# A change to a kernel

A Trainium2 kernel in raw Bass. Each change is traced through the code before it is run; then its result is given, and at the end why.

## The inputs

From the reference program:

~~~python
D_MODEL = 1024
BATCH = 1
SEQ = 256
DEPTH = 2
D_MIX = 2 * D_MODEL
SSD_WIDTH = D_MIX // 2
SSD_HEAD_DIM = 64
SSD_HEADS = SSD_WIDTH // SSD_HEAD_DIM
SSD_GROUPS = 2
SSD_STATE = 64
SSD_CONV = 4
SSD_CHUNK = 128
D_XBC = SSD_WIDTH + 2 * SSD_GROUPS * SSD_STATE
D_SSD_IN = SSD_WIDTH + D_XBC + SSD_HEADS
MLSTM_WIDTH = D_MIX // 4
MLSTM_HEAD_DIM = 128
MLSTM_HEADS = MLSTM_WIDTH // MLSTM_HEAD_DIM
MLSTM_CONV = 4
MLSTM_CHUNK = 128
D_MLSTM_IN = 2 * MLSTM_WIDTH + 2 * MLSTM_HEADS
RWKV_WIDTH = D_MIX // 4
RWKV_HEAD_DIM = 64
RWKV_HEADS = RWKV_WIDTH // RWKV_HEAD_DIM
RWKV_DECAY_RANK = 64
RWKV_AAA_RANK = 64
RWKV_GATE_RANK = 128
D_RWKV_IN = 3 * RWKV_WIDTH + RWKV_DECAY_RANK + RWKV_AAA_RANK + RWKV_GATE_RANK
D_IN = D_SSD_IN + D_MLSTM_IN + D_RWKV_IN
D_FF = 2816
FFN_HALF = 0.5
EPS = 1e-6
RWKV_GN_EPS = 64e-5
_first_inputs = first_inputs
_narrow_inputs = first_inputs
CTX_LEN = 256
GRID_W = 64
N_MIXERS = 2
FFN_DIM = 2816
N_FOURIER_GROUPS = 4
RET_HEADS = 4
N_MOD = 9
def setup_inputs(seed=0):
    out = dict(first_inputs(seed))
    for name, value in second_inputs(seed + 1).items():
        if name != "x":
            out[name + "_2"] = value
    return out
def setup_inputs(seed=0):
    import zlib
    import numpy as np
    out = dict(_drawn_inputs(seed))
    spreads = {}
    factors = {'ctx_2': 7.327,
     'c_ctx_2': 6.366,
     'ada_b_2': 8.0,
     'norm_g_2': 8.0,
     'final_g_2': 7.871,
     'four_b_2': 64.0,
     'ret_decay_2': 7.111}
    for name, (base, spread) in spreads.items():
        noise = np.random.default_rng([zlib.crc32(name.encode()), seed]).standard_normal(out[name].shape)
        drawn = base * np.exp(spread * noise) if base else spread * noise
        out[name] = jnp.asarray(drawn.astype(out[name].dtype))
    for name, factor in factors.items():
        out[name] = (out[name] * factor).astype(out[name].dtype)
    return out
~~~

## The kernel

This version passes the check below. Parts that the changes do not touch are left out, as marked.

~~~python
from contextlib import ExitStack
import numpy as np
import concourse.bass as bass
from concourse import mybir
F32 = mybir.dt.float32
F32R = mybir.dt.float32r
ALU = mybir.AluOpType
ACT = mybir.ActivationFunctionType
AX = mybir.AxisListType.X
P = 128
DECAY = float(np.exp(-0.5))
COLS1 = [("n1", 8), ("nm", 8), ("n2", 8), ("cw", 56), ("cb", 14), ("sn", 8), ("mn", 4), ("mu", 14),
         ("w0", 4), ("a0", 4), ("kk", 4), ("ka", 4), ("rk", 4), ("lw", 4), ("lb", 4)]
NCOL1 = sum(n for _, n in COLS1)
NCOLS = 2 * NCOL1 + 2 * 24 + 2 * 72 + 32
MASKS = ["ident", "tri", "ones", "negT", "neg", "bones", "l2", "l2t", "l4", "l8", "l16", "l32", "l64", "i2"]
RAW = 8
# ... lines 18 to 23 stand in the diff
        self.sem, self.n, self.at, self.counting = sem, 0, {}, True
class Part:
    def __init__(self, line, who):
        self.line, self.who = line, who
    def mark(self, *key):
        line = self.line
        line.n += 1
        if line.counting:
            line.at[(self.who, *key)] = line.at[(self.who, "end")] = line.n
        return line.sem, 1
    def __getitem__(self, key):
        key = (self.who, *key) if isinstance(key, tuple) else (self.who, key)
        return self.line.sem, self.line.at.get(key, 1) if self.line.counting else self.line.at[key]
    def ran(self):
        return (self.who, "end") in self.line.at
class Loads:
    def __init__(self, sem, count=1):
        self.sem, self.all = sem, (sem, 16 * count)
    def mark(self):
        return self.sem, 16
class Counting:
    def matmul(self, *a, **k):
        return self
    transpose = activation = tensor_tensor = tensor_scalar = scalar_tensor_tensor = tensor_copy = matmul
    tensor_reduce = reciprocal = memset = tensor_tensor_scan = dma_start = then_inc = matmul
class Engine:
    def __init__(self, eng, chained):
        self.eng, self.chained, self.seen, self.before = eng or Counting(), chained, {}, None
        self.counting = eng is None
    def wait_ge(self, sem, n):
        if n > self.seen.get(sem.name, 0):
            self.seen[sem.name] = n
            if not self.counting:
                self.eng.wait_ge(sem, n)
    def __call__(self):
        if self.chained and self.before:
            self.wait_ge(*self.before)
        return self.eng
    def mark(self, part, *key):
        inc = part.mark(*key)
        self.before = part.line.sem, part.line.n
        return inc
def mm(p, o, l, r, start=True, stop=True):
    return p().matmul(o, l, r, start=start, stop=stop, skip_group_check=True)
def mm3(p, o, wh, wl, xh, xl, start, stop):
    mm(p, o, wh, xh, start, False)
    mm(p, o, wh, xl, False, False)
    return mm(p, o, wl, xh, False, stop)
def bc(a, n):
    return a.unsqueeze(1).broadcast_to([a.shape[0], n, a.shape[1]])
def bl(a, n):
    return a.unsqueeze(2).broadcast_to([a.shape[0], a.shape[1], n])
def v256(b):
    return b[:, :].rearrange("p (a b) -> p a b", b=256)
def v128(b):
    return b[:, :].rearrange("p (a b) -> p a b", b=128)
def v64(b):
    return b[:, :].rearrange("p (a b) -> p a b", b=64)
def half(c):
    return slice((c % 2) * 256, (c % 2) * 256 + 256)
class Map:
    def __init__(self, nc, at, over=""):
        self.nc, self.at, self.name = nc, at, over
    def take(self, name, *shape, dt=F32):
        t = self.nc.alloc_sbuf_tensor_at(self.name + name, [P, *shape], dt, offset=self.at)
        self.at += (4 * int(np.prod(shape)) + 31) // 32 * 32
        assert self.at <= END
        return t[tuple(ALL for _ in range(len(shape) + 1))]
    def over(self, name):
        return Map(self.nc, self.at, self.name + name)
    def split(self, name, *shape):
        return self.take(name + "_h", *shape, dt=F32R), self.take(name + "_l", *shape, dt=F32R)
class Core:
    def __init__(self, nc, A, ctx):
        self.nc, self.A, self.ctx = nc, A, ctx
        self.lines, self.stages, self.order, self.opening = {}, {}, [], {}
        m = Map(nc, (nc.sbuf_base + LINE - 1) // LINE * LINE)
        at = [m.at + 8192 * i for i in range(5)] + [END - 8192 * (2 + i) for i in range(RAW - 5)]
        m.at = at[4] + 8192
        self.raw = [Map(nc, at[i]).take(f"raw{i}", 2048) for i in range(RAW)]
        self.far = at[3]
        self.lo = [Map(nc, at[i]).take(f"lo{i}", 2048, dt=F32R) for i in range(RAW)]
# ... lines 106 to 118 left out
        m.at = (m.at + LINE) // 256 * 256 + LINE
        self.free, self.end = m.at, END
        self.hi.append(Map(nc, m.at).take("hi2", 2048, dt=F32R))
# ... lines 122 to 132 left out
        self.xa = [self.xt[:, t, :] for t in range(2)]
# ... lines 134 to 142 left out
    def at(self, offset, name, *shape):
        return Map(self.nc, self.free + offset).take(name, *shape)
    def split(self, offset, name, *shape):
        return Map(self.nc, self.free + offset).split(name, *shape)
    def area(self, his=2):
        return Map(self.nc, self.free + (8192 if his == 3 else 0))
    def col(self, l, name, i=0, n=1):
        at = l * NCOL1
# ... lines 151 to 155 left out
    def plan(self):
# ... lines 157 to 159 left out
        for pos, name in enumerate(self.order):
# ... lines 161 to 180 left out
        for pos, name in enumerate(self.order):
            ends[name, self.phase[pos]] = pos
        first = 0
        for w, (s, n, r, width, pos) in enumerate(self.weights):
            if n == 0 and s.spare is not None:
                self.hi.append(s.spare)
                self.hislot.append((len(self.hi) - 1, None))
                self.early[next(i for i, n in enumerate(used) if n + 4 > w)].append(w)
# ... lines 189 to 200 left out
            if before is not None:
                t, _, _, _, free = self.weights[before]
                if self.phase[free] >= t.phases - t.tail:
                    free = ends[t.key, t.phases - 1]
                    if t is not s and free > first:
                        first = max(first, ends[s.key, 0])
                first = max(first, free)
                assert free < pos
                if free == first:
# ... lines 210 to 229 left out
        before = self.hislot[w][1]
# ... lines 231 to 240 left out
        for src, width, s, _, i, _, before in self.tiles:
# ... lines 242 to 252 left out
    def run(self, name, e, split=None):
        going = {}
        for pos, which in enumerate(self.order):
# ... lines 256 to 258 left out
            for w in self.early[pos] if split else ():
                split(e, w)
            next(going[which], None)
            for w in self.late[pos] if split else ():
                split(e, w)
class Stage:
    phases, his, places, since, tail, spare, his_first, near, hold = 1, 0, 0, (), 1, None, 0, 5, {}
    def __init__(self, K, kind, who, after=()):
        self.K, self.after, self.tiles, self.mine, self.last_of = K, after, {}, [], {}
# ... lines 268 to 283 left out
class Setup(Stage):
# ... lines 285 to 290 left out
        K, A = self.K, self.K.A
# ... lines 292 to 301 left out
        K, A = self.K, self.K.A
# ... lines 303 to 311 left out
    def vector(self, v):
        v().memset(self.K.st[:, 500:501], -0.5).then_inc(*v.mark(self.dv, "half"))
# ... lines 314 to 317 left out
    def gpsimd(self, g):
        g.wait_ge(*self.dv["half"])
# ... lines 320 to 334 left out
        K = self.K
# ... lines 336 to 350 left out
class Norm(Stage):
    idle = None
    def __init__(self, K, who, before, rows, hs, xs, o, scale, bias=None, mod=None, turn=None):
        super().__init__(K, "norm", who)
        self.before, self.rows, self.hs, self.scale, self.bias, self.mod = before, rows, hs, scale, bias, mod
        self.xs, self.o = xs, o
# ... lines 357 to 363 left out
        at = 2 * (j % 4) if len(self.rows) == 2 else 2 + 2 * (j % 3)
# ... lines 365 to 371 left out
    def tensor(self, p):
        K = self.K
# ... lines 374 to 379 left out
        p.wait_ge(*self.dv["xs", self.turn[-1]])
        for j, pair in enumerate(self.pairs):
            for m, (c, s) in enumerate(pair):
# ... lines 383 to 385 left out
                for t in range(2):
                    p.wait_ge(*(self.dv if c < 4 else self.ac)["xs", 2 * s + t])
                    x = p().transpose(b[:, t * 128:(t + 1) * 128], self.xs[:, 2 * s + t, c * 128:(c + 1) * 128], K.ident)
                x.then_inc(*p.mark(self.pe, "tr", j, m))
        yield
    def scalar(self, a):
        halves = [slice(0, 512), slice(512, 1024)]
        for i, t in enumerate(self.turn):
            for h, c in enumerate(halves):
                for s in self.before:
                    s.row(a, t, h)
                a().activation(self.xs[:, t, c], self.rows[t][:, c], ACT.Square, scale=1.0 / 32,
# ... lines 398 to 404 left out
        for j, pair in enumerate(self.pairs):
# ... lines 406 to 416 left out
            a().activation(self.hs[0][self.part(j)], self.out(j), ACT.Copy).then_inc(*a.mark(self.ac, "hi", j))
        yield
    def scaled_act(self, a, t):
        a.wait_ge(*self.po["r", t])
        a().activation(self.xs[:, t, 512:1024], self.rows[t][:, 512:1024], ACT.Copy,
                       scale=self.r[:, t:t + 1]).then_inc(*a.mark(self.ac, "xs", t))
    def scaled_dve(self, v, t):
        v.wait_ge(*self.po["r", t])
        v().tensor_scalar(self.xs[:, t, 0:512], self.rows[t][:, 0:512], self.r[:, t:t + 1], None,
                          ALU.mult).then_inc(*v.mark(self.dv, "xs", t))
    def vector(self, v):
        for i, t in enumerate(self.turn):
# ... lines 429 to 437 left out
        for j, pair in enumerate(self.pairs):
# ... lines 439 to 451 left out
        K, at = self.K, 8 * (3 * j + 1)
# ... lines 453 to 455 left out
    def low(self, v, j):
        v.wait_ge(*self.ac["hi", j])
        v().tensor_tensor(self.hs[1][self.part(j)], self.out(j), self.hs[0][self.part(j)].bitcast(F32),
# ... lines 459 to 474 left out
        K = self.K
# ... lines 476 to 490 left out
        K = self.K
# ... lines 492 to 511 left out
class Gated:
    def __init__(self, gates, rows, rot):
        self.gates, self.rows, self.rot = gates, rows, rot
    def vector(self, v, s, k, t, h, bank):
        c = slice(h * 512, (h + 1) * 512)
        o = self.rot[:, h, :]
        self.gates.done(v)
        v().tensor_tensor(o, bank[:, :], self.gates.gb[:, t // 2, c], ALU.mult).then_inc(*v.mark(s.dv, "out", k, t, h))
# ... lines 520 to 523 left out
class Half:
    gates = None
# ... lines 526 to 536 left out
class Ffn(Stage):
    def __init__(self, K, who, norm, finish, gu, down, parts, nt, rot, hf):
        super().__init__(K, "ffn", who)
        self.norm, self.finish, self.parts, self.nt = norm, finish, parts, nt
        self.his, self.places = (3, 8) if nt == 2 else (2, 7)
        self.rot, self.hf, self.tail, self.loads = rot, hf, nt, ()
        ph, j, n = 0, 0, 0
        self.groups, self.hold = [], {}
        for k, count in enumerate(parts):
# ... lines 546 to 565 left out
        at = 4 * (k % 2) + 2 * (j % 2)
# ... lines 567 to 573 left out
    def tensor(self, p):
        K, nt, N, hs, hf = self.K, self.nt, 128 * self.nt, self.norm.hs, self.hf
        self.enter(p)
        n, J = 0, 0
        for k, count in enumerate(self.parts):
            for j in range(count):
# ... lines 580 to 586 left out
                for h, o in enumerate(self.pair(k, J)):
                    for c in range(8):
                        if J == 0:
                            self.norm.ready(p, c)
                        x = mm3(p, o, wh[:, c, h, :], wl[:, c, h, :], hs[0][:, c, 0:N], hs[1][:, c, 0:N], c == 0, c == 7)
# ... lines 592 to 596 left out
            if k == 0 and self.finish.gates:
                p.wait_ge(*self.finish.gates.rows.ac["row"])
            for group in self.groups[k]:
# ... lines 600 to 605 left out
                for at, ((i, chunk), t) in enumerate(order):
# ... lines 607 to 612 left out
                    for h in range(2):
                        c = slice(h * 512, (h + 1) * 512)
                        x = mm3(p, self.back(k, t, h)[:, :], hf[0][:, j, rows], hf[1][:, j, rows], wh[:, c], wl[:, c],
# ... lines 616 to 627 left out
    def scalar(self, a):
        N = 128 * self.nt
# ... lines 630 to 633 left out
        for k, count in enumerate(self.parts):
            for j in range(count):
                s = self.rot[:, J % 3, :]
# ... lines 637 to 644 left out
                a().activation(self.hf[0][:, j, 0:N], s, ACT.Copy).then_inc(*a.mark(self.ac, "hi", J))
# ... lines 646 to 654 left out
    def vector(self, v):
        N = 128 * self.nt
        self.enter(v)
        J = 0
        for k, count in enumerate(self.parts):
            for j in range(count):
                s = self.rot[:, J % 3, :]
# ... lines 662 to 665 left out
                v().tensor_tensor(self.hf[1][:, j, 0:N], s, self.hf[0][:, j, 0:N].bitcast(F32),
# ... lines 667 to 678 left out
class RowNorm(Stage):
    phases = 2
    def __init__(self, K, who, before, gain, junk, src, result=None, ctx=None):
        super().__init__(K, "rows", who)
        self.before, self.gain, self.junk, self.src, self.result, self.ctx = before, gain, junk, src, result, ctx
# ... lines 684 to 692 left out
    def scalar(self, a):
        K = self.K
        for t in range(2):
            for h in range(2):
# ... lines 697 to 699 left out
                a().activation(self.junk[:, t, c], K.xa[t][:, c], ACT.Square, scale=1.0 / 32,
# ... lines 701 to 708 left out
    def vector(self, v):
        K = self.K
        v.wait_ge(*self.loaded.all)
        for t in range(2):
# ... lines 713 to 717 left out
            for h in range(2):
                c = slice(512 * h, 512 * h + 512)
                v().scalar_tensor_tensor(out=K.xa[t][:, c], in0=K.xa[t][:, c], scalar=r, in1=self.gain[:, c], op0=ALU.mult,
                                         op1=ALU.mult).then_inc(*v.mark(self.dv, "x", t, h))
            yield
    def store(self, sp):
        o = self.result.rearrange("o (t p) d -> t p (o d)", p=P)
        for t in range(2):
            for h in range(2):
                c = slice(512 * h, 512 * h + 512)
                sp.wait_ge(*self.dv["x", t, h])
                sp().dma_start(o[t][:, c], self.K.xa[t][:, c]).then_inc(*self.stored.mark())
        sp.wait_ge(*self.stored.all)
class Mixer:
    def __init__(self, K, l):
# ... lines 733 to 737 left out
        assert m.at == K.free + 10240
        self.hx = m.split(who + "hx", 8, 256)
        self.gl = m.take(who + "gl", 256)
        assert m.at == K.free + ROWS
        far = Map(K.nc, K.far)
# ... lines 743 to 746 left out
        self.ys = out.split("ys", 16, 256)
# ... lines 748 to 766 left out
        self.Xt = Map(K.nc, first).take(who + "Xt", 2, 1024)
        self.zt = Map(K.nc, first + 8192).take(who + "zt", 2, 1024)
        self.sw = Map(K.nc, first + 16384).take(who + "sw", 3, 4, 128)
        self.ot = Map(K.nc, first + 24576).take(who + "ot", 2, 512)
        rest = Map(K.nc, first + 28672).over(who + "rest")
# ... lines 772 to 780 left out
        xt, zt = (Map(K.nc, first + i).split(who + f"ys{i}", 4, 256) for i in (0, 8192))
# ... lines 782 to 797 left out
        self.l, self.M, self.norm = l, M, norm
# ... lines 799 to 810 left out
        A, l, small = self.K.A, self.l, self.M.small
# ... lines 812 to 816 left out
        K = self.K
# ... lines 818 to 829 left out
        K, us = self.K, self.M.us
# ... lines 831 to 841 left out
class Prep(Stage):
# ... lines 843 to 852 left out
    def tensor(self, p):
        K, M, ps = self.K, self.M, self.K.ps
        t1, A, D = M.t[1], self.ac, self.dv
# ... lines 856 to 858 left out
        for j, name in enumerate(("w", "a")):
            rows = slice(64 * j, 64 * j + 64)
            for c in range(4):
                mm(p, ps[2 * j + c // 2][:, half(c)], M.small[rows, c * 128:(c + 1) * 128],
# ... lines 863 to 872 left out
        for c in range(4):
            mm(p, ps[c // 2][:, half(c)], M.spread[0:8, c, :], M.t[2][0:8, 0, :]).then_inc(*p.mark(self.pe, "rn", c))
# ... lines 875 to 877 left out
        for c in range(4):
            mm(p, ps[2 + c // 2][:, half(c)], K.bones, M.t[3][:, c, :]).then_inc(*p.mark(self.pe, "rk", c))
        yield
        p.wait_ge(*D["kkn", 1])
        for q, name in enumerate(("v", "KR0", "abe", "k")):
# ... lines 883 to 905 left out
    def scalar(self, a):
        K, M, l, ps = self.K, self.M, self.l, self.K.ps
# ... lines 908 to 914 left out
        for c in range(4):
            a.wait_ge(*self.pe["w", c | 1])
            a().activation(M.sgw[:, c, :], ps[c // 2][:, half(c)], ACT.Sigmoid,
                           bias=K.col(l, "w0", c)).then_inc(*a.mark(self.ac, "w", c))
        yield
        for c in range(4):
            a.wait_ge(*self.pe["a", c | 1])
            a().activation(M.ab[:, c, :], ps[2 + c // 2][:, half(c)], ACT.Sigmoid,
# ... lines 923 to 943 left out
        K, M, l, ps = self.K, self.M, self.l, self.K.ps
# ... lines 945 to 1002 left out
class Inv(Stage):
# ... lines 1004 to 1007 left out
    def tensor(self, p):
        K, M, ps = self.K, self.M, self.K.ps
        E, D, A, G = self.pe, self.dv, self.ac, self.po
        self.enter(p)
        for T in range(2):
# ... lines 1013 to 1073 left out
            for i in range(2):
# ... lines 1075 to 1079 left out
                for h in range(8):
                    c, j = divmod(h, 2)
                    hs, os = slice(h * 64, (h + 1) * 64), slice(64 * j, 64 * j + 64)
                    mm(p, b[os, c * 128:c * 128 + 64], M.nT[rs, T * 8 + h, 0:64], M.bet[rs, T, hs])
                    mm(p, b[os, c * 128 + 64:c * 128 + 128], M.cht[rs, T, hs], M.vt[rs, T, hs], True, False)
                    x = mm(p, b[os, c * 128 + 64:c * 128 + 128], M.bet[rs, T, hs], M.nT[rs, T * 8 + h, 64:128],
# ... lines 1086 to 1089 left out
        K, M, ps = self.K, self.M, self.K.ps
# ... lines 1091 to 1114 left out
        K, M, ps, D = self.K, self.M, self.K.ps, self.dv
# ... lines 1116 to 1164 left out
        K, M, G = self.K, self.M, self.po
# ... lines 1166 to 1189 left out
class Scan(Stage):
# ... lines 1191 to 1196 left out
        K, M, ps, E, D = self.K, self.M, self.K.ps, self.pe, self.dv
# ... lines 1198 to 1248 left out
    def scalar(self, a):
        M, l = self.M, self.l
        self.enter(a)
        for i, nm in enumerate(("mlstm_wq", "mlstm_wk", "mlstm_wv")):
# ... lines 1253 to 1281 left out
        K, M, l, ps, E, D = self.K, self.M, self.l, self.K.ps, self.pe, self.dv
# ... lines 1283 to 1330 left out
        self.M, self.norm, self.prep = M, norm, prep
# ... lines 1332 to 1339 left out
        K, M, E, hx = self.K, self.M, self.pe, self.M.hx
# ... lines 1341 to 1383 left out
class RestOut(Stage):
    phases = 25
    def __init__(self, K, l, M, rest, inv):
        super().__init__(K, "rout", f"rout{l}")
# ... lines 1388 to 1390 left out
        K, M, E = self.K, self.M, self.rest.pe
# ... lines 1392 to 1426 left out
    def columns(self, c):
        return self.rest.bank(c // 2)[:, half(c)] if c < 10 else self.M.xm[:, c - 10, :]
    def vector(self, v):
        K, M, D = self.K, self.M, self.dv
# ... lines 1431 to 1452 left out
        v().tensor_scalar(M.nA, M.nA, -1.0, None, ALU.mult).then_inc(*v.mark(D, "A"))
# ... lines 1454 to 1457 left out
class Turned(Stage):
# ... lines 1459 to 1466 left out
    def turn_act(self, a, first, count, banks, name):
        for c in range(count):
            a.wait_ge(*self.pe["back", c // 2])
            a().activation(self.M.yc[first + c][0], self.K.ps[banks[c // 2]][:, half(c)], ACT.Copy,
                           scale=self.K.col(self.l, name, c)).then_inc(*a.mark(self.ac, "hi", c))
    def turn_dve(self, v, first, count, banks, name):
        for c in range(count):
            hi, lo = self.M.yc[first + c]
            v.wait_ge(*self.ac["hi", c | 1])
            v().scalar_tensor_tensor(out=lo, in0=self.K.ps[banks[c // 2]][:, half(c)], scalar=self.K.col(self.l, name, c),
                                     in1=hi.bitcast(F32), op0=ALU.mult, op1=ALU.subtract).then_inc(*v.mark(self.dv, "lo", c))
class Ssd(Turned):
# ... lines 1479 to 1488 left out
        K, M, ps, E, D, A = self.K, self.M, self.K.ps, self.pe, self.dv, self.ac
# ... lines 1490 to 1569 left out
    def scalar(self, a):
        K, M, ps, E, D, A = self.K, self.M, self.K.ps, self.pe, self.dv, self.ac
        self.enter(a)
        for n in range(4):
# ... lines 1574 to 1576 left out
            if n == 1:
                a.wait_ge(*D["en"])
                a().activation(self.wd, self.en, ACT.Exp).then_inc(*a.mark(A, "wd"))
                a().activation(self.xa1, self.acu[:, 16:32], ACT.Exp).then_inc(*a.mark(A, "xa"))
# ... lines 1581 to 1610 left out
        K, M, ps, E, D, A = self.K, self.M, self.K.ps, self.pe, self.dv, self.ac
# ... lines 1612 to 1659 left out
        K, M, T, g, q = self.K, self.M, n // 4, n // 2 % 2, n % 2
# ... lines 1661 to 1669 left out
    def add_across(self, v, g):
        M = self.M
        tmp, x = M.xw[:, g * 512:(g + 1) * 512], M.Xt[:, 1, g * 512:(g + 1) * 512]
        v.wait_ge(*self.ac["xa"])
# ... lines 1674 to 1679 left out
        K, M = self.K, self.M
# ... lines 1681 to 1697 left out
class Mlstm(Turned):
# ... lines 1699 to 1713 left out
    def tensor(self, p):
        K, M, ps, E, D, A = self.K, self.M, self.K.ps, self.pe, self.dv, self.ac
        xcc, xm, qT, kT, vt, Dm = M.xc[:, 10:14, :], M.xm, self.qT, self.kT, self.vt, self.Dm
        four = [slice(h * 128, (h + 1) * 128) for h in range(4)]
# ... lines 1718 to 1723 left out
        for T in range(2):
            for h in range(4):
                at = 4 * T + h
                mm(p, ps[4 + T][:, four[h]], M.nl[:, at:at + 1].broadcast_to([P, 128]), K.tri, True, False)
                x = mm(p, ps[4 + T][:, four[h]], M.li[:, at:at + 1].broadcast_to([P, 128]), K.ident, False, True)
# ... lines 1729 to 1740 left out
        for h in range(4):
            x = mm(p, ps[6][:, four[h]], xcc[:, h, 0:128], M.sw[:, 1, h, :])
        x.then_inc(*p.mark(E, "kt"))
        yield
        for T in range(2):
            p.wait_ge(*A["qk", 1 + T])
            for h in range(4):
                x = mm(p, ps[4 if T else 7][:, four[h]], xm[:, h, tok[T]], M.sw[:, 2, h, :])
# ... lines 1749 to 1756 left out
        for h in range(4):
            x = mm(p, ps[6][:, four[h]], M.kt[:, h, :], M.vw[:, h, :])
# ... lines 1759 to 1766 left out
        for T in range(2):
            p.wait_ge(*D["s", T])
            for h in range(4):
                x = p().transpose(ps[4 if T else 5][:, four[h]], Dm[T][:, h, :], K.ident)
# ... lines 1771 to 1776 left out
        for h in range(4):
            mm(p, ps[6][:, four[h]], qT[:, h, tok[1]], self.Cs[:, h, :])
# ... lines 1779 to 1801 left out
        K, M, ps, E, D, A = self.K, self.M, self.K.ps, self.pe, self.dv, self.ac
# ... lines 1803 to 1866 left out
        K, M, ps, E, D, A = self.K, self.M, self.K.ps, self.pe, self.dv, self.ac
# ... lines 1868 to 1948 left out
class MixOut(Stage):
# ... lines 1950 to 1965 left out
    def tensor(self, p):
        K = self.K
        yield
        p.wait_ge(*self.ssd.dv["lo", 7])
        for q in range(7):
            parts = [(q + i, c) for i in range(2 if q == 6 else 1) for c in range(2)]
            order = [(a, t) for t in range(2) for a in parts] if q == 6 else [(a, t) for a in parts for t in range(2)]
            for at, ((n, c), t) in enumerate(order):
# ... lines 1974 to 2011 left out
class Out(Stage):
# ... lines 2013 to 2021 left out
    def tensor(self, p):
        K, ys = self.K, self.ys
        self.enter(p)
        yield
        for q in range(7):
            parts = [(q + i, c) for i in range(2 if q == 6 else 1) for c in range(2)]
            order = [(a, t) for t in range(2) for a in parts] if q == 6 else [(a, t) for a in parts for t in range(2)]
            for at, ((n, chunk), t) in enumerate(order):
# ... lines 2030 to 2076 left out
class Fourier(Stage):
    his, phases, places, tail = 2, 15, 7, 4
    def __init__(self, K, who, before, l, rows, finish):
        super().__init__(K, "four", who)
        self.before, self.l, self.rows, self.finish = before, l, rows, finish
        self.Z, self.fs = K.at(0, "fZ", 2, 4, 257), K.split(16384, "fs", 8, 512)
        self.wx, self.d2, self.mid = K.at(67584, "fwx", 1024), K.at(63488, "fd2", 2, 512), K.at(71680, "fmid", 256)
        self.wxs = [Map(K.nc, K.free + at).take(f"fwx{at}", 1024, dt=F32R) for at in (12288, 67584)]
        self.hT, self.rot, self.d1 = K.at(72704, "fhT", 8, 256), K.at(80896, "frot", 2, 512), K.at(84992, "fd1", 2, 257)
        self.sines, self.fx = K.at(87104, "fsin", 2, 256), K.split(98304, "fx", 512)
        self.xs = [K.at(0, "fxs0", 2, 1024), K.at(90112, "fxs", 2, 1024)]
        self.ms, self.r = K.st[:, 0:4].rearrange("p (t h) -> p t h", h=2), K.st[:, 8:10]
        self.first, self.second = Loads(K.sem("four_first")), Loads(K.sem("four_second"), 2)
        for q, t in enumerate(back_tiles(K.A["four_w_2"], 0, 8)):
# ... lines 2091 to 2100 left out
    def tensor(self, p):
        K, E = self.K, self.pe
        yield
        for s in range(2):
            for i in range(21):
# ... lines 2106 to 2111 left out
                if i < 8:
                    for t in range(2):
                        p.wait_ge(*(self.dv if i < 4 else self.ac)["xs", s, t])
                        x = p().transpose(b[:, t * 128:(t + 1) * 128], self.xs[s][:, t, i * 128:(i + 1) * 128], K.ident)
# ... lines 2116 to 2121 left out
                else:
                    g = i - 16
                    p.wait_ge(*self.second.all)
                    for h in range(2 if g < 4 else 1):
                        for m in range(2):
                            if g < 4:
                                self.emptied(p, 21 * s + 8 + 4 * m + g)
                                z, o = self.Z[:, m, g, h * 128:(h + 1) * 128], b[:, half(h)]
                            else:
                                z, o = self.Z[:, m, :, 256], b[0:4, 0:256]
                            x = mm(p, o, z, self.d2[:, m, half(h)], m == 0, m == 1)
# ... lines 2133 to 2137 left out
        for q in range(4):
            wh, wl = (w.rearrange("p (c n) -> p c n", n=1024) for w in self.ready(p, q))
            order = [(jj, t) for jj in range(2) for t in range(4)] if q < 3 else [(jj, t) for t in range(4) for jj in range(2)]
            for at, (jj, t) in enumerate(order):
# ... lines 2142 to 2159 left out
    def scalar(self, a):
        K, E, A, l = self.K, self.pe, self.ac, self.l
# ... lines 2162 to 2165 left out
        for s in range(2):
            for i in range(21):
# ... lines 2168 to 2180 left out
                elif i >= 16:
# ... lines 2182 to 2188 left out
                    if g:
                        a.wait_ge(*self.dv["e", n - 1])
                        a().activation(self.fs[0][:, 2 * g - 2:2 * g, half(s)], self.rot[:, (g - 1) % 2, :].rearrange(
                            "p (a b) -> p a b", a=2), ACT.Copy).then_inc(*a.mark(A, "hi", s, g - 1))
                    if g == 4:
                        a.wait_ge(*self.dv["e", n])
                        a().activation(self.fx[0][0:5, half(s)], self.mid[0:5, :], ACT.Copy).then_inc(*a.mark(A, "hi", s, 4))
# ... lines 2196 to 2207 left out
    def squares(self, a, s):
        for t in range(2):
            for h in range(2):
                c = slice(512 * h, 512 * h + 512)
                self.before.row(a, 2 * s + t, h)
                a().activation(self.xs[s][:, t, c], self.rows[2 * s + t][:, c], ACT.Square, scale=1.0 / 32,
                               accum_out=self.ms[:, t, h:h + 1]).then_inc(*a.mark(self.ac, "sq", s, t, h))
    def norm_act(self, a, s):
        for t in range(2):
            a.wait_ge(*self.po["r", s, t])
            a().activation(self.xs[s][:, t, 512:1024], self.rows[2 * s + t][:, 512:1024], ACT.Copy,
                           scale=self.r[:, t:t + 1]).then_inc(*a.mark(self.ac, "xs", s, t))
    def vector(self, v):
        K, E, D, l = self.K, self.pe, self.dv, self.l
# ... lines 2222 to 2226 left out
        for s in range(2):
            for i in range(21):
                n = 21 * s + i
                if self.mine_dve(n):
# ... lines 2231 to 2237 left out
                    elif i < 20:
                        g = i - 16
                        u, sines, o = self.bank(n)[:, 0:256], self.sines[:, g % 2, :], self.rot[:, g % 2, :]
# ... lines 2241 to 2245 left out
                    else:
# ... lines 2247 to 2251 left out
                        fx = (slice(0, 5), half(s))
# ... lines 2253 to 2271 left out
    def low(self, v, s, g):
        fs = (ALL, slice(2 * g, 2 * g + 2), half(s))
        v.wait_ge(*self.ac["hi", s, g])
        v().tensor_tensor(self.fs[1][fs], self.rot[:, g % 2, :].rearrange("p (a b) -> p a b", a=2),
                          self.fs[0][fs].bitcast(F32), ALU.subtract).then_inc(*v.mark(self.dv, "lo", s, g))
    def norm_dve(self, v, s):
# ... lines 2278 to 2281 left out
        for t in range(2):
            v.wait_ge(*self.po["r", s, t])
            v().tensor_scalar(self.xs[s][:, t, 0:512], self.rows[2 * s + t][:, 0:512], self.r[:, t:t + 1], None,
                              ALU.mult).then_inc(*v.mark(self.dv, "xs", s, t))
# ... lines 2286 to 2297 left out
class Ret(Stage):
# ... lines 2299 to 2301 left out
        self.norm, self.yT = norm, yT
# ... lines 2303 to 2316 left out
    def project(self, p, h, kh):
        K, hs = self.K, self.norm.hs
        wh, wl = (w.rearrange("p (k n) -> p k n", k=4) for w in self.ready(p, 6 * h + kh))
        for m in range(2):
            for k in range(4):
# ... lines 2322 to 2324 left out
                mm3(p, K.ps[0][:, m * 256:(m + 1) * 256], wh[:, k, n0:n0 + 128], wl[:, k, n0:n0 + 128],
                    hs[0][:, kk, 0:256], hs[1][:, kk, 0:256], kk == 0 and m == 0, kk == 7)
        for m in range(2):
            if h == 0:
                self.norm.ready(p, 7 if m or kh else 3)
            for k in range(4):
                n0, kk = 256 + m * 128, 4 * kh + k
                x = mm3(p, K.ps[1 + m][:, :], wh[:, k, n0:n0 + 128], wl[:, k, n0:n0 + 128], hs[0][:, kk, :],
                        hs[1][:, kk, :], kk == 0, kk == 7)
        x.then_inc(*p.mark(self.pe, "tile", 6 * h + kh))
    def halves(self, p, h, kh, first, banks):
        K, hs, D, A, n = self.K, self.norm.hs, self.dv, self.ac, 6 * h + first + kh
        wh, wl = (w.rearrange("p (k n) -> p k n", k=4) for w in self.ready(p, n))
        for t, b in enumerate(banks):
# ... lines 2339 to 2345 left out
            for k in range(4):
                kk = 4 * kh + k
                x = mm3(p, K.ps[b][:, :], hs[0][:, kk, c], hs[1][:, kk, c], wh[:, k, :], wl[:, k, :], kk == 0, kk == 7)
        x.then_inc(*p.mark(self.pe, "tile", n))
    def tensor(self, p):
        K, ps, E, D, A = self.K, self.K.ps, self.pe, self.dv, self.ac
# ... lines 2352 to 2354 left out
        for h in range(4):
# ... lines 2356 to 2360 left out
            for tj in range(4):
                keys, c = self.qr[:, 1] if tj < 2 else self.qk[:, 2], slice(tj % 2 * 128, tj % 2 * 128 + 128)
                for m in range(2):
                    x = mm(p, ps[tj // 2][:, half(tj)], keys[:, m, c], self.qr[:, 0, m, :], m == 0, m == 1)
# ... lines 2365 to 2394 left out
        K, ps, E, D, A, C = self.K, self.K.ps, self.pe, self.dv, self.ac, self.K.A
# ... lines 2396 to 2436 left out
        K, ps, E, D, A = self.K, self.K.ps, self.pe, self.dv, self.ac
# ... lines 2438 to 2458 left out
            yield
            for q in range(2):
                v.wait_ge(*E["w", h, q])
                v().tensor_tensor(self.w[:, 2 * q:2 * q + 2], v256(ps[q]), self.M[:, 2 * q:2 * q + 2],
                                  ALU.mult).then_inc(*v.mark(D, "w", h, q))
            yield
            for t in range(2):
                v.wait_ge(*E["y", h, t])
                v().tensor_copy(y[:, t, :], ps[5 + t][:, :]).then_inc(*v.mark(D, "y", h, t))
            v().tensor_reduce(self.mu, y, AX, ALU.add).then_inc(*v.mark(D, "sum", h))
            v().tensor_scalar(self.mu, self.mu, 1.0 / 512, None, ALU.mult).then_inc(*v.mark(D, "mu", h))
            for t in range(2):
                v().tensor_scalar(y[:, t, :], y[:, t, :], self.mu[:, t:t + 1], None,
                                  ALU.subtract).then_inc(*v.mark(D, "yc", h, t))
            yield
            v.wait_ge(*self.po["r", h])
            for t in range(2):
                v.wait_ge(*A["g", h, t])
                v().scalar_tensor_tensor(out=y[:, t, :], in0=y[:, t, :], scalar=self.va[:, t:t + 1], in1=self.g[:, t, :],
                                         op0=ALU.mult, op1=ALU.mult).then_inc(*v.mark(D, "yn", h, t))
            yield
            yield
    def gpsimd(self, g):
        va = self.va
        self.enter(g)
        yield
        yield
        for h in range(4):
            for _ in range(4):
                yield
            g.wait_ge(*self.ac["sq", h, 1])
            g().tensor_scalar(va, va, 1.0 / 512, 1e-6, ALU.mult, ALU.add).then_inc(*g.mark(self.po, "ms", h))
            g().tensor_tensor(va, va, self.K.st[:, 500:501].broadcast_to([P, 2]), ALU.pow).then_inc(*g.mark(self.po, "r", h))
            yield
            yield
def network(K):
    A, order, stages = K.A, K.order, K.stages
    filled, rows_of = [0], []
    def put(name, stage):
        stages[name], stage.key = stage, name
        return stage
    def run(s):
        order.append(s.key)
    def fill(n=1):
        for _ in range(n):
            if filled[0] < Ada.phases:
                filled[0] += 1
                run(K.ada)
    def fill_to(tiles):
        while filled[0] < min(4 * tiles, Ada.phases):
            fill()
    def ffn(s, gates=(), late=0):
        gates = list(gates)
        for k, count in enumerate(s.parts):
            for j in range(count):
                run(s)
                if s.nt == 4:
                    fill(4)
                elif filled[0] or j > 3:
                    fill()
                if gates and j >= late:
                    run(gates.pop(0))
            for g in s.groups[k]:
                if len(g) == 1:
                    for _ in range(s.nt if g == s.groups[k][-1] else 1):
                        run(s)
                    if s.nt == 2:
                        fill(2)
    def join(s, *norms):
        norm = norms[-1]
        for t in range(s.tail):
            run(s)
            if len(norms) > 1:
                if t:
                    run(norm)
                run(norms[0])
            elif s.tail < 4 or t:
                run(norm)
        if s.tail == 4 or len(norms) > 1:
            run(norm)
# ... lines 2539 to 2549 stand in the diff
            for _ in range(3):
                run(norm)
            run(setup)
        else:
            join(before, norm)
        if (l, which) != (1, 2):
            ffn(s)
        return s
    def mixers(l, before):
        M = Mixer(K, l)
        norm = put(f"mn{l}", Norm(K, f"mn{l}", [before], K.xa, M.hx, K.at(ROWS, f"mn{l}xs", 2, 1024),
                                  K.at(ROWS + 8192, f"mn{l}no", 3, 512), lambda c, s: K.col(l, "nm", c)))
        norm.idle = 0, 14
        prw = put(f"prw{l}", ProjRw(K, l, M, norm))
        prep = put(f"prep{l}", Prep(K, l, M, prw))
        inv = put(f"inv{l}", Inv(K, l, M, prep))
        scan = put(f"scan{l}", Scan(K, l, M, inv))
        rest = put(f"rest{l}", Rest(K, l, M, norm, prep))
        ev = put(f"rout{l}", RestOut(K, l, M, rest, inv))
        ssd = put(f"ssd{l}", Ssd(K, l, M, scan, ev))
        ml = put(f"ml{l}", Mlstm(K, l, M, scan, ev, ssd))
        out = put(f"out{l}", MixOut(K, f"out{l}", M, rest, scan, ssd, ml, A["w_out"][l], Whole(K.xa)))
        def beside(s, *counts):
            for n in counts:
                run(s)
                for i in range(n):
                    run(rest)
        def conv(n=1):
            for _ in range(n):
                run(ev)
        join(before, norm)
        for _ in range(prw.phases):
            run(prw)
        for i in range(4):
            run(rest)
        beside(prep, 0, 4, 6, 6, 2, 4, 2, 0)
        beside(inv, 1, 1)
        conv()
        beside(inv, 1, 1)
        conv()
        beside(inv, 1, 2)
        conv()
        beside(inv, 1, 2)
        conv()
        beside(inv, 1, 1)
        conv()
        beside(inv, 1, 1)
        conv()
        beside(inv, 1, 2)
        conv()
        beside(inv, 2, 1)
        conv()
        beside(inv, 1, 1)
        for i in range(2):
            beside(inv, 1)
            conv()
            beside(inv, 1)
        beside(inv, 1, 1, 1)
        conv()
        beside(inv, 2, 2)
        conv()
        beside(inv, 3)
        beside(scan, 4)
        conv()
        beside(scan, 4)
        conv(2)
        beside(scan, 6)
        conv(7)
        beside(scan, 3, 3, 4, 4)
        conv()
        for i in range(10):
            run(rest)
        beside(scan, 10)
        conv(2)
        for s in "osmsmsmsmsmsmsmsmsmsmsmsmsmsmsmsmomomomomoo":
            run({"s": ssd, "m": ml, "o": out}[s])
        return out, [ssd, ml]
# ... lines 2627 to 2633 stand in the diff
                                    lambda c, v: K.mods[:, l, 24 * j + c, v:v + 1], (l, j), turn))
        if j == 0:
            rows_of.append(put(f"grow{l}", GateRows(K, l, norm, 6)))
        gates = put(name + "g", Gates(K, name + "g", [norm], rows_of[l], j, nt // 2, gb))
        s = put(name, Ffn(K, name, norm, Gated(gates, rows, K.at(fin, name + "fin", 2, 512)), A["ffn_gu_2"][l, j // 2],
                          A["ffn_w_down_2"][l, j // 2], parts, nt, K.at(rot, name + "rot", 3, N), hf))
        if spare:
            s.spare = Map(K.nc, K.free + spare).take(name + "hi", 2048, dt=F32R)
        return norm, [rows_of[l]] * (0 if j else 2) + [gates], s
    setup = put("set", Setup(K))
    K.setup, K.ada = setup, put("ada", Ada(K, setup))
    run(setup)
    K.opening = {0: 3, 1: 4}
    ct = Map(K.nc, K.end - 8192).take("ct", 2, 1024)
    both = K.xa + [ct[:, t, :] for t in range(2)]
    s = setup
# ... lines 2650 to 2660 stand in the diff
    join(s, rows1, norm)
    ffn(half, gates)
    gb, rot = K.at(49152, "four_gb", 2, 1024), K.at(59392, "four_fin", 2, 512)
    gates = put("fourgates", Gates(K, "fourg", [half], rows_of[0], 1, 2, gb))
    four = put("four", Fourier(K, "four", half, 0, both, Gated(gates, both, rot)))
    for s in (half, half, four, half, half, four, gates, four, four, four, four, four, four):
# ... lines 2667 to 2674 stand in the diff
    fill_to(72)
    before = half
    norm, gates, half = half_ffn(1, 0, 4, [11, 11], both, before, 45056, 61440, (0, 16384), 90112, 32768, 38912,
                                 (45056, 67584), 69632)
    norm.idle = 0, 22
    join(before, norm)
    ffn(half, gates)
    yT, hs = K.at(8192, "retyT", 16, 256), K.split(24576, "reths", 8, 512)
    m = Map(K.nc, K.free + 57344)
    norm = put("retn", Norm(K, "retn", [half], both, hs, K.at(8192, "retxs", 4, 1024), K.at(57344, "retno", 3, 512),
                            lambda c, v: K.sct[:, c, v:v + 1], lambda c, v: K.mods[:, 1, 24 + c, v:v + 1], (1, 1)))
    ret = put("ret", Ret(K, "ret", norm, yT, ct, m))
    ret.spare = K.area().take("rethi", 2048, dt=F32R)
    assert m.at <= K.end - 2 * 8192, (m.at, K.end - 2 * 8192)
    ys = K.split(24576, "ys", 16, 256)
    gb, rot = K.at(57344, "retgb", 1, 1024), K.at(63488, "retfin", 2, 512)
    gates = put("retgates", Gates(K, "retg", [ret], rows_of[1], 1, 1, gb))
    rout = put("retout", Out(K, "retout", [ret], A["ret_w_out_2"][0], yT, ys, Gated(gates, K.xa, rot), 6))
    norm.idle = 0, 22
    join(half, norm)
    for _ in range(ret.phases):
        run(ret)
    for q in range(rout.phases - rout.tail):
# ... lines 2698 to 2704 stand in the diff
    join(rout, norm)
    ffn(half, gates)
    K.final = put("rows2", RowNorm(K, "rows2", [half], K.at(83968, "fg", 1024), K.at(53248, "junk2", 2, 1024), A["final_g_2"],
                                   K.out))
    half.loads = [K.final]
    for _ in range(half.tail):
        run(half)
        run(K.final)
def build(nc, A, out):
    with ExitStack() as ctx:
        K = Core(nc, A, ctx)
        K.out = out
        network(K)
        K.plan()
        for name in ("pe", "ac", "dv", "po"):
            program(K, name, None)
        K.start_over()
        block = ctx.enter_context(nc.Block())
        @block.sync
        def _(eng):
            sp = Engine(eng, False)
            K.setup.sync(sp)
            K.fetch(sp)
            K.final.store(sp)
        @block.tensor
        def _(eng):
            program(K, "pe", eng)
        @block.scalar
        def _(eng):
            program(K, "ac", eng)
        @block.vector
        def _(eng):
            program(K, "dv", eng)
        @block.gpsimd
        def _(eng):
            program(K, "po", eng)
def program(K, name, eng):
    e = Engine(eng, name != "pe")
    K.run(name, e, {"ac": K.split_hi, "dv": K.split_lo}.get(name))
def constants():
    f = np.float32
    i = np.arange(128)
    a, b = np.meshgrid(i, i, indexing="ij")
    ch = a // 64 == b // 64
    def level(n):
        h = n // 2
        return ((a // n == b // n) & (a % n < h) & (b % n >= h)).astype(f)
    m = dict(ident=np.eye(128), tri=a <= b, ones=np.ones((128, 128)), negT=np.where(a <= b, 0, -1e30),
             neg=np.where(b <= a, 0, -1e30), bones=ch, l2=level(2).T, l2t=level(2), l4=level(4), l8=level(8),
             l16=level(16), l32=level(32), l64=level(64), i2=np.hstack([np.eye(128)[:, :64] + np.eye(128)[:, 64:]] * 2))
    c = {"c_msk": np.stack([np.asarray(m[n], f) for n in MASKS], 1)}
    strict, incl = (ch & (a < b)).astype(f), (ch & (a <= b)).astype(f)
    c["c_mask2"] = np.stack([strict, incl], 1)
    c["c_scan"] = np.broadcast_to((np.arange(256) % 64 != 0).astype(f), (128, 256)).copy()
    n = np.arange(256)
    ang = 2 * np.pi * ((n[:, None] * n[None, :]) % 256) / 256
    C, S = np.cos(ang), np.sin(ang)
    d1 = np.concatenate([C[:, :128], S[:, :128], C[:, 128:129]], 1).astype(f)
    d2 = (np.concatenate([C, S], 1) / 256).astype(f)
    c["c_dft1"] = d1.reshape(2, 128, 257).transpose(1, 0, 2).copy()
    c["c_dft2"] = d2.reshape(2, 128, 512).transpose(1, 0, 2).copy()
    inv = (f(10000.0) ** (-np.arange(64, dtype=f) / f(64))).astype(f)
    row, colm = (n // 64).astype(f), (n % 64).astype(f)
    g = np.concatenate([row[:, None] * inv, colm[:, None] * inv], 1).astype(f)
    c["c_rope"] = np.stack([np.cos(g).T, np.sin(g).T], 1).astype(f)
    dif = n[None, :] - n[:, None]
    t = np.stack([np.concatenate([np.maximum(dif, 0), 256 + dif]), np.concatenate([np.maximum(-dif, 0), 256 - dif])])
    c["c_far"] = t.astype(f).reshape(2, 4, 128, 256).transpose(2, 0, 1, 3).copy()
    t = np.stack([dif >= 0, dif <= 0]).astype(f)
    c["c_which"] = t.reshape(2, 2, 128, 256).transpose(2, 0, 1, 3).copy()
    return c
def layout(x):
    col = lambda a: np.ascontiguousarray(a).reshape(-1, 128).T
    d = {}
    def tiles(w, n):
        m = w.shape[1] // n
        return np.ascontiguousarray(w.reshape(8, 128, m, n).transpose(2, 1, 0, 3)).reshape(m, 128, 8 * n)
    def gate_up(g, u):
        w = np.stack([g.reshape(8, 128, 22, 128), u.reshape(8, 128, 22, 128)])
        return np.ascontiguousarray(w.transpose(3, 2, 1, 0, 4)).reshape(22, 128, 2048)
# ... lines 2785 to 2809 left out
    for n in ("x", "mlstm_wq", "mlstm_wk", "mlstm_wv", "rwkv_w_up", "rwkv_a_up", "rwkv_g_up", "w_out", "ctx_2",
              "final_norm", "final_g_2", "ret_w_out_2"):
# ... lines 2812 to 2840 left out
    arrays, A = {}, {}
# ... lines 2842 to 2844 left out
        A[name] = nc.dram_tensor("in_" + name, a.shape, mybir.dt.from_np(a.dtype), kind="ExternalInput").ap()
# ... lines 2846 to 2849 left out
~~~

## The check

Each version is built for the chip and then run in the instruction-level simulator with its race detector on. The run must end, and the outputs must be finite and agree with the reference within bounds. A version can fail by a data race, a semaphore race, a deadlock, NaN or inf, wrong values, a read of memory that it has not written, or a refusal by the build. The simulator fills memory that was never written with NaN and refuses most reads of bytes that still belong to an earlier tile.

## Change 1, to the kernel above

~~~diff
--- before.py
+++ after.py
@@ -18,6 +18,7 @@
 ROWS = 27648
 END = 229248
 LINE = 128
+BEGINS = {"f10": 32, "f20": 96, "f11": 160, "f21": 224, "half12": 192, "half00": 32, "half02": 224, "half10": 0}
 ALL = slice(None)
 class Line:
     def __init__(self, sem):
@@ -2539,11 +2540,11 @@
         run(norm)
     def first(l, which, before, since=()):
         name, gain = f"f{which}{l}", "n1" if which == 1 else "n2"
-        norm = put(name + "n", Norm(K, name + "n", [before], K.xa, K.split(8192, name + "hs", 8, 256),
-                                    K.at(ROWS, name + "xs", 2, 1024), K.at(ROWS + 8192, name + "no", 3, 512),
+        norm = put(name + "n", Norm(K, name + "n", [before], K.xa, K.split(8192 + BEGINS[name], name + "hs", 8, 256),
+                                    K.at(ROWS + 256, name + "xs", 2, 1024), K.at(ROWS + 8192 + 256, name + "no", 3, 512),
                                     lambda c, s: K.col(l, gain, c)))
         s = put(name, Ffn(K, name, norm, Half(K.xa), A[f"ffn{which}_w_gate_up"][l], A[f"ffn{which}_w_down"][l], [22], 2,
-                          K.at(8192 + 16384, name + "rot", 3, 256), K.split(ROWS + 16384, name + "hf", 22, 256)))
+                          K.at(8192 + 16384 + 256, name + "rot", 3, 256), K.split(ROWS + 16384, name + "hf", 22, 256)))
         s.since = since
         norm.idle = None if before is setup else (0, 15) if which == 1 else (4, 15)
         if before is setup:
@@ -2627,7 +2628,7 @@
     def half_ffn(l, j, nt, parts, rows, before, xs, o, hs, gb, rot, fin, hf, spare, turn=None):
         name, N = f"half{l}{j}", 128 * nt
         gb = K.at(gb, name + "gb", nt // 2, 1024)
-        hs = [Map(K.nc, K.free + at).take(f"{name}hs{i}", 8, N, dt=F32R) for i, at in enumerate(hs)]
+        hs = [Map(K.nc, K.free + at + BEGINS[name]).take(f"{name}hs{i}", 8, N, dt=F32R) for i, at in enumerate(hs)]
         hf = [Map(K.nc, K.free + at).take(f"{name}hf{i}", max(parts), N, dt=F32R) for i, at in enumerate(hf)]
         norm = put(name + "n", Norm(K, name + "n", [before], rows[:nt], hs, K.at(xs, name + "xs", nt, 1024),
                                     K.at(o, name + "no", 3, 512), lambda c, v: K.sct[:, c, v:v + 1],
@@ -2650,11 +2651,11 @@
     for l in range(2):
         s = first(l, 1, s)
         s = first(l, 2, *mixers(l, s))
-    rows1 = put("rows1", RowNorm(K, "rows1", [s], K.at(89088, "fn", 1024), K.at(ROWS, "junk1", 2, 1024), A["final_norm"],
+    rows1 = put("rows1", RowNorm(K, "rows1", [s], K.at(89344, "fn", 1024), K.at(ROWS, "junk1", 2, 1024), A["final_norm"],
                                  None, ct))
     s.loads = [rows1]
-    norm, gates, half = half_ffn(0, 0, 4, [11, 11], both, rows1, ROWS, ROWS + 16384, (0, 72704), 16384, 93184, 89088,
-                                 (ROWS, 50176), 16384, [2, 3, 0, 1])
+    norm, gates, half = half_ffn(0, 0, 4, [11, 11], both, rows1, ROWS, ROWS + 16384, (0, 72704), 16640, 93440, 89344,
+                                 (ROWS, 50176), 16640, [2, 3, 0, 1])
     norm.idle = 0, 30
     ffn(s, [norm, norm], late=8)
     fill_to(36)
@@ -2667,8 +2668,8 @@
         run(s)
     for _ in range(3):
         run(four)
-    norm, gates, half = half_ffn(0, 2, 4, [11, 11], both, four, 0, 16384, (45056, 61440), 90112, 77824, 83968, (0, 22528),
-                                 90112)
+    norm, gates, half = half_ffn(0, 2, 4, [11, 11], both, four, 0, 16384, (45056, 61440), 90368, 78080, 84224, (0, 22528),
+                                 90368)
     norm.idle = 0, 17
     join(four, norm)
     ffn(half, gates)
@@ -2698,7 +2699,8 @@
         run(rout)
         if q < 1:
             run(gates)
-    norm, gates, half = half_ffn(1, 2, 2, [22], K.xa, rout, 8192, 16384, (53248, 61440), 69632, 79872, 75776, (8192, 30720),
+    norm, gates, half = half_ffn(1, 2, 2, [22], K.xa, rout, 8192, 16384, (53248, 61440), 69632 + 256,
+                                 79872, 75776, (8192, 30720),
                                  None)
     half.since = [ret]
     norm.idle = 0, 21
~~~

### Trace

1. The diff, in its order.
 - `BEGINS`: byte offsets 0 to 224 per stage name, all multiples of 32.
 - `first`: `hs` moves to 8192+B, `xs` and `no` move by 256, and `rot` moves to 24832. `hf` stays.
 - `half_ffn`: both `hs` areas gain `BEGINS[name]`.
 - `rows1`: `fn` moves to 89344. half00: `gb`, `rot`, `fin` and `spare` move by 256.
 - half02: `gb` 90368, `rot` 78080, `fin` 84224, `spare` 90368.
 - half12: `gb` 69888, the rest unchanged.
 - No semaphore, PSUM bank, wait or loop is altered, so only SBUF byte ranges are at stake.

2. Does every lookup of `BEGINS` succeed? `first` builds f"f{which}{l}", giving f10, f20, f11 and f21. `half_ffn` builds half00, half02, half10 and half12. All eight keys exist. Every moved start is a multiple of 32, so 4-byte operands stay element-aligned, as the Trainium skill's SBUF page asks. Closed.

3. `first`, in bytes from `K.free`.
 - `hs` is two areas of 8·256·4 = 8192. With the largest B, 224 for f21, it spans 8416 to 24800.
 - `rot` spans 24832 to 24832+3072 = 27904.
 - `xs` spans 27904 to 36096, `no` spans 36096 to 42240, `hf` starts at 44032.
 - `hf` ends at 44032+45056 = 89088, below `fn` at 89344.
 - Within the stage nothing overlaps.

4. Can `rot`, now 256 bytes past ROWS, collide with the next norm's `xs` at ROWS? For f10, mn0's Square writes 27648 onward only after `s.row(a, t, h)`. The third slot of `rot` was last used at J=20. Its scalar Copy precedes on the same chained queue, and the vector subtract that makes `hf[1]` is earlier on vector than the row it finishes. The row wait therefore covers both readers.

5. half00n runs twice inside f21 (`[norm, norm], late=8`) with turn 2, 3. Its `xs[2]` begins at 27648+8192 = 35840, and f21n's `xs` now reaches 36096. Are f21's transposes finished? Scalar makes f21's `hi` from the transposed banks before those gate phases, and vector's `low` waits on `self.ac["hi", j]`. Both engines have passed the transposes by j = 8. Closed.

6. half00, N = 512.
 - `hs` spans 32 to 16416 and 72736 to 89120.
 - `gb` and `spare` span 16640 to 24832, which ends exactly where f21's `rot` begins.
 - `fin` spans 89344 to 93440 and `rot` 93440 to 99584.
 - The early split into `spare` covers f21's old `hs`, last read by the gate matmuls, well before the last four weight tiles of the down projection.
 - Fourier, also with seven places, already uses up to 102400. No overrun shows.

7. half02.
 - `hs` spans 45280 to 61664 and 61664 to 78048. `rot` spans 78080 to 84224. `fin` spans 84224 to 88320.
 - `gb` and `spare` are 8192 bytes each: 90368 to 98560.
 - Before the change the two ran from 90112 to 98304.
 - The stage that runs before it is Fourier. `self.xs[1]` is `K.at(90112, "fxs", 2, 1024)`, 90112 to 98304. Next comes `K.split(98304, "fx", 512)`, with `fx_h` at 98304 to 100352.
 - The old `spare` lay exactly on Fourier's `xs[1]`. The new one covers the first 256 bytes of `fx_h`, columns 0 to 63 of every partition.

8. Is `fx_h` live when `spare` is written?
 - Columns 0 to 63 belong to `half(0)`. `a().activation(self.fx[0][0:5, half(s)], self.mid[0:5, :], ACT.Copy)` writes them at s = 0, g = 4.
 - `fx` holds the five rows left beyond the eight chunks of `fs`. It is an operand of the back projection together with `wxs`. That projection starts after s = 1 ends, in the loop over q = 0 to 3. The exact fx matmul lies in left-out lines 2142 to 2159.
 - So fx has to survive from s = 0 into the q loop.

9. When does the write to `spare` come? `plan` has `self.hi.append(s.spare)`, `self.hislot.append((len(self.hi) - 1, None))` and `self.early[next(i for i, n in enumerate(used) if n + 4 > w)].append(w)`.
 - The early place is up to four weight tiles before the stage's first tile. Fourier has four tiles (`for q in range(4)`), so with w = W+4 the test passes once n exceeds W, about the first of Fourier's back tiles, unless other tiles lie between.
 - `run` then calls `split(e, w)` on scalar before that phase of Fourier is advanced. Scalar's high part fills all 2048 columns of the area.

10. Does a wait order that write behind the fx matmul? The second member of the `hislot` pair is None, so no earlier tile of that slot is recorded to wait for. The split must wait for its raw DMA, but that load does not depend on a PE read of fx. If the fx matmul is in q = 3, whose order is grouped by t, the scalar write comes several phases earlier. If it is in q = 0, only a chance wait for another hi slot could order it. The Trainium skill says engines run independently and meet only through semaphores. The body of `split_hi` is left out, so this is strong but not certain.

11. The remaining places. half12: `hs` 53440 to 69824, `gb` 69888 to 73984, `fin` 75776, `rot` 79872 to 82944, `fg` 83968: disjoint. half10 has offset 0; its `spare`, 69632 to 77824, covers half02's `hs[1]`, whose gate reads precede the last down tiles. f20n against MixOut's operands depends on left-out addresses and cannot be formed.

12. Weighing. The name lookups, `first`, half00 and half12 close. The open fault is half02's `spare` over `fx_h`: a scalar write without a recorded predecessor against a tensor read in Fourier's back projection. The race detector should meet it before the damaged numbers are compared, so the forecast is a data race, with doubt left by the unseen fx line and `split_hi`.

Verdict before the run: it fails with a data race (chance of passing: 35 in 100).

### Result

The version read memory that it had not written, or went out of bounds.

~~~text
RuntimeError: Attempt to read data for sbuf tensor fx_h_263 (id: 220) accessed memory that's potentially conflicting with
  - half02hi_276 (line 89, 
~~~

## Trying a fix

Steps 7 to 10 found this: fx_h_263 (id 220) is the tensor read, half02hi_276 (line 89, where the message is cut) the spare over it. The spare must again end at 98304; gb, first written in half02, may stay at 90368.

~~~diff
--- before.py
+++ after.py
@@ -2670,5 +2670,5 @@
         run(four)
     norm, gates, half = half_ffn(0, 2, 4, [11, 11], both, four, 0, 16384, (45056, 61440), 90368, 78080, 84224, (0, 22528),
-                                 90368)
+                                 90112)
     norm.idle = 0, 17
     join(four, norm)
~~~

The spare then covers 90112 to 98304, exactly Fourier's second xs, as in the passing kernel, and clears fx_h. Its partial overlap with gb at 90368 to 98560 keeps the former order, and gb reaches fx_h's bytes only after Fourier's back projection. No memory is added. The moved starts elsewhere were traced as disjoint or ordered, but the left-out mixer addresses could still hide a second fault. Chance of passing: 83 in 100.

The patched version passed the check.

The run confirms that ending the spare at 98304 clears the refusal; the patched version was not run on a chip. It cures the overlap and gives up only the spare's 256-byte shift. "The spare must again end at 98304" is too strong: it has to miss `fx_h`, the other bytes that Fourier still uses when the spare is filled, and whatever is written before half02 has read the spare. That `gb` is "first written in half02", after Fourier's back projection, rests partly on left-out lines: `join(four, norm)` stands before `ffn(half, gates)` in print, but the body of `Gates` with its waits does not.

## Why change 1 failed

The deciding rule comes from the check: most reads of bytes that still belong to an earlier tile are refused, and that needs no race. Before the change the spare lay exactly on Fourier's `xs[1]`, whose transposes finish at i < 8 of s = 1, so an early split met nothing that the back tiles still needed.

A chip would likely be harmed too (not run): the split would replace the first 64 columns of `fx_h` with weight values before they are read.

The trace in hindsight. The trace reached the right bytes in steps 7 to 9. Step 12 went wrong: "The race detector should meet it before the damaged numbers are compared". It weighed the race detector only against the comparison with the reference and left out the test that the check states in print: the simulator "refuses most reads of bytes that still belong to an earlier tile".

Step 10 spent its effort on whether a wait orders the write behind the matmul. That matters for a race. The ownership test needs only a read of `fx_h` after the spare is written, and steps 8 and 9 already made that likely. Step 7 listed `gb` on the same bytes as the spare. The patched version leaves `gb` there and passes, so the early fill of the spare is what separates the two.

To carry over. When a change shifts a hand-placed buffer that is filled ahead of its stage, work out its new start and end and compare the whole range with every buffer that the stages running at the time of the fill still use. If two differently named tiles share bytes and one is read after the other is written, expect this simulator's tile-ownership refusal as a possible first failure, not only a race.
